# A change to a kernel

A Trainium2 kernel in Tile for eight cores. Each change is traced through the code before it is run; then its result is given, and at the end why.

## The inputs

From the reference program:

~~~python
D_MODEL = 1024
BATCH = 1
SEQ = 256
DEPTH = 2
D_MIX = D_MODEL
D_A = D_MIX // 4
H_A = 4
HD_A = D_A // H_A
CHUNK = 128
D_B = D_MIX // 2
H_B = 4
DH_B = D_B // (2 * H_B)
D_C = D_MIX // 4
G_C = 4
GD_C = D_C // G_C
POOL_WINDOWS = (2, 4, 8, 16)
D_IN = 2 * D_A + 3 * D_B + D_C
Q_BLOCK = 128
NUM_BUCKETS = 32
MAX_EXACT = NUM_BUCKETS // 2
MAX_DISTANCE = 128
D_FF = 2816
N_EXPERTS = 8
TOP_K = 2
D_FF_EXPERT = 3584
N_DENSE = (DEPTH + 1) // 2
N_MOE = DEPTH // 2
ALPHA = (2 * DEPTH) ** 0.25
BETA = (8 * DEPTH) ** -0.25
EPS = 1e-5
kernel_name = "hybrid_gmlp_diffattn_pool_moe_deepnorm"
F32 = jnp.float32
_drawn_inputs = setup_float32
def setup_float32(seed: int = 0) -> dict:
    key = jax.random.key(0)
    ks = jax.random.split(key, 24)
    nrm = lambda k, shape, sc: jax.random.normal(k, shape, F32) * sc
    return {
        "x": nrm(ks[0], (BATCH, SEQ, D_MODEL), 1.0),
        "w_in": nrm(ks[1], (DEPTH, D_MODEL, D_IN), D_MODEL ** -0.5),
        "w_out": nrm(ks[2], (DEPTH, D_MIX, D_MODEL), BETA * D_MIX ** -0.5),
        "gmlp_ws": nrm(ks[3], (DEPTH, H_A, CHUNK, CHUNK), CHUNK ** -0.5),
        "gmlp_bs": 1.0 + nrm(ks[4], (DEPTH, H_A, CHUNK), 0.02),
        "lam_q1": nrm(ks[5], (DEPTH, DH_B), 0.1),
        "lam_k1": nrm(ks[6], (DEPTH, DH_B), 0.1),
        "lam_q2": nrm(ks[7], (DEPTH, DH_B), 0.1),
        "lam_k2": nrm(ks[8], (DEPTH, DH_B), 0.1),
        "diff_subln_g": 1.0 + nrm(ks[9], (DEPTH, 2 * DH_B), 0.02),
        "rel_bias": nrm(ks[10], (NUM_BUCKETS, H_B), 0.5),
        "pool_w": nrm(ks[11], (DEPTH, G_C, GD_C, GD_C), GD_C ** -0.5),
        "pool_scale": 1.0 + nrm(ks[12], (DEPTH, D_C), 0.1),
        "ln1_g": 1.0 + nrm(ks[13], (DEPTH, D_MODEL), 0.02),
        "ln1_b": nrm(ks[14], (DEPTH, D_MODEL), 0.02),
        "ln2_g": 1.0 + nrm(ks[15], (DEPTH, D_MODEL), 0.02),
        "ln2_b": nrm(ks[16], (DEPTH, D_MODEL), 0.02),
        "ffn_w1": nrm(ks[17], (N_DENSE, D_MODEL, D_FF), D_MODEL ** -0.5),
        "ffn_w3": nrm(ks[18], (N_DENSE, D_MODEL, D_FF), D_MODEL ** -0.5),
        "ffn_w2": nrm(ks[19], (N_DENSE, D_FF, D_MODEL), BETA * D_FF ** -0.5),
        "router_w": nrm(ks[20], (N_MOE, D_MODEL, N_EXPERTS), D_MODEL ** -0.5),
        "moe_w1": nrm(ks[21], (N_MOE, N_EXPERTS, D_MODEL, D_FF_EXPERT), D_MODEL ** -0.5),
        "moe_w3": nrm(ks[22], (N_MOE, N_EXPERTS, D_MODEL, D_FF_EXPERT), D_MODEL ** -0.5),
        "moe_w2": nrm(ks[23], (N_MOE, N_EXPERTS, D_FF_EXPERT, D_MODEL), BETA * D_FF_EXPERT ** -0.5),
    }
def setup_float32(seed=0):
    import zlib
    import numpy as np
    out = dict(_drawn_inputs(seed))
    spreads = {}
    factors = {'gmlp_bs': 26.165, 'lam_q1': 2.706, 'diff_subln_g': 7.128, 'pool_scale': 3.912}
    for name, (base, spread) in spreads.items():
        noise = np.random.default_rng([zlib.crc32(name.encode()), seed]).standard_normal(out[name].shape)
        drawn = base * np.exp(spread * noise) if base else spread * noise
        out[name] = __import__('jax').numpy.asarray(drawn.astype(out[name].dtype))
    for name, factor in factors.items():
        out[name] = (out[name] * factor).astype(out[name].dtype)
    return out
def setup_inputs():
    return {k: jnp.asarray(v).astype(jnp.bfloat16) for k, v in setup_float32(0).items()}
~~~

## The kernel

This version passes the check below. Parts that the changes do not touch are left out, as marked.

~~~python
import math
import numpy as np
import ml_dtypes
from concourse import mybir, bass
BF = mybir.dt.bfloat16
F32 = mybir.dt.float32
U32 = mybir.dt.uint32
I32 = mybir.dt.int32
ACT = mybir.ActivationFunctionType
ALU = mybir.AluOpType
AX = mybir.AxisListType
ALPHA = 4.0 ** 0.25
EPS = 1e-5
# ... lines 14 to 24 left out
        "pool_scale": (None, HEAD),
        "ffn_w1": (None, None, ALL8),
        "ffn_w3": (None, None, ALL8),
        "ffn_w2": (None, ALL8, None),
        "moe_w1": (None, None, None, ALL8),
        "moe_w3": (None, None, None, ALL8),
        "moe_w2": (None, None, ALL8, None),
    }
def _bucket(d):
    if d < 16:
        return d
    v = 16 + int(math.log(np.float32(d) / 16) / math.log(128 / 16) * 16)
    return min(v, 31)
def _tables():
    cst = np.zeros((128, 7, 128), np.float32)
    cst[:, 0] = np.eye(128)
    cst[:, 1] = np.eye(128)[::-1]
    cst[:, 2] = 1.0 / 1024
    cst[:, 3] = 1.0 / 128
# ... lines 44 to 49 stand in the diff
        for j in range(256):
            d = 127 - j
            oh[c, _bucket(d) if d >= 0 else 32, 0, j] = 1
            d = 255 - j
            oh[c, _bucket(d) if c == 1 else 32, 1, j] = 1
    pm = np.zeros((8, 128, 2, 128), np.float32)
    for pid in range(8):
        h, c = divmod(pid, 2)
        w = (2, 4, 8, 16)[h]
        for t in range(128):
            tg = t + 128 * c
            cnt = min(tg + 1, w)
            for sg in range(tg - cnt + 1, tg + 1):
                if sg >= 128 * c:
                    pm[pid, sg - 128 * c, 0, t] += 1.0 / cnt
                else:
                    pm[pid, sg, 1, t] += 1.0 / cnt
            pm[pid, t, 0, t] -= 1.0
    b = ml_dtypes.bfloat16
    return cst.astype(b), oh.astype(b), pm.astype(b)
def kernel(tc, ins, outs):
    nc = tc.nc
    out = outs[0]
    V, S, T, G, Q = nc.vector, nc.scalar, nc.tensor, nc.gpsimd, nc.sync
# ... lines 74 to 82 left out
    with st:
        wp = st.enter_context(tc.sbuf_pool(name="wp", bufs=1))
        sp = st.enter_context(tc.sbuf_pool(name="sp", bufs=1))
        EW = 7168 + 4096
        mega = wp.tile([128, 8, EW], BF, name="mega")
        def carve(e, lo, n, pat, **kw):
            return mega[:, e, lo:lo + n].rearrange(pat, **kw)
        early = [0]
        def E(shape, dt=BF):
            n = int(np.prod(shape[1:])) * (2 if dt == F32 else 1)
            lo = early[0]
            early[0] = lo + (n + 15) // 16 * 16
            assert early[0] <= EW
            a = mega[0:shape[0], 7, lo:lo + n]
            if dt == F32:
                a = a.bitcast(F32)
            names = "bcdefg"[:len(shape) - 1]
            return a.rearrange(f"p ({' '.join(names)}) -> p {' '.join(names)}", **dict(zip(names, shape[1:]))) if len(shape) > 2 else a
# ... lines 101 to 105 left out
        wo = [carve(6, 7680, 2048, "p (k n) -> p k n", k=2), wo1[:]]
        cst = wp.tile([128, 7, 128], BF, name="cst")
        S.dma_start(out=cst[:], in_=cst_d[:, :, :])
        ident, anti, o1024, o128, tri, ones, tri8 = (cst[:, i, :] for i in range(7))
        rel = wp.tile([33, 1], BF, name="rel")
        V.memset(rel[32:33, :], NEG)
        S.dma_start(out=rel[0:32, :], in_=ins["rel_bias"][:, :])
        oh = E([33, 512], BF)
        S.dma_start(out=oh[:], in_=oh_d[bass.ds(cc_, 1), :, :, :].rearrange("o p a b -> (o p) (a b)"))
        x_own = E([128, 1024], BF)
        Q.dma_start(out=x_own[:], in_=ins["x"][0, bass.ds(cc_ * 128, 128), :])
        x_oth = E([128, 1024], BF)
        Q.dma_start(out=x_oth[:], in_=ins["x"][0, bass.ds(128 - cc_ * 128, 128), :])
        GRP = ((0, 128, 512), (128, 128, 1024), (512, 64, 256), (448, 64, 0), (256, 128, 1536), (384, 64, 2048))
        def load_wi(l, lo, hi):
            src = ins["w_in"][l, :, :].rearrange("(k p) n -> p k n", p=128)
            return [Q.dma_start(out=wi[l][:, :, off:off + n], in_=src[:, :, bass.ds(hh * n + base, n)]) for off, n, base in GRP[lo:hi]]
        load_wi(0, 0, 2)
        held = load_wi(0, 2, 6)
        lnrow = E([66, 128], BF)
        for i, n in enumerate(("ln1_g", "ln1_b", "ln2_g", "ln2_b")):
            S.dma_start(out=lnrow[16 * i:16 * i + 16, :], in_=ins[n][:, :].rearrange("l (k p) -> (l k) p", p=128))
        S.dma_start(out=lnrow[64:66, :], in_=ins["diff_subln_g"][:, :])
        lamt = E([1, 4, 128], BF)
        for i, n in enumerate(("lam_q1", "lam_k1", "lam_q2", "lam_k2")):
            G.dma_start(out=lamt[:, i, :], in_=ins[n][:, :].rearrange("l d -> (l d)").rearrange("(o n) -> o n", o=1))
        wsn = E([128, 2, 128], BF)
        S.dma_start(out=wsn[:], in_=ins["gmlp_ws"][:, 0, :, :].rearrange("l t s -> t l s"))
        bsr = E([1, 2, 128], BF)
        G.dma_start(out=bsr[:], in_=ins["gmlp_bs"][:, :, :].rearrange("l o t -> o l t"))
        pm = E([128, 2, 128], BF)
        G.dma_start(out=pm[:], in_=pm_d[bass.ds(pid, 1), :, :, :].rearrange("o p a b -> (o p) a b"))
        pw = E([64, 2, 64], BF)
        G.dma_start(out=pw[:], in_=ins["pool_w"][:, 0, :, :].rearrange("l c d -> c l d"))
        psr = wp.tile([128, 2], BF, name="psr")
        G.dma_start(out=psr[64:128, :], in_=ins["pool_scale"][:, :].rearrange("l d -> d l"))
        def load_wo(l):
            w = ins["w_out"][l, :, :]
            held.append(Q.dma_start(out=wo[l][0:64, 0, :], in_=w[bass.ds(hh * 64, 64), :]))
            held.append(Q.dma_start(out=wo[l][64:128, 0, :], in_=w[bass.ds(hh * 64 + 768, 64), :]))
            held.append(Q.dma_start(out=wo[l][:, 1, :], in_=w[bass.ds(hh * 128 + 256, 128), :]))
        x_tok = E([32, 1024], BF)
        for c in range(2):
            held.append(Q.dma_start(out=x_tok[16 * c:16 * c + 16, :], in_=ins["x"][0, bass.ds(pid * 16 + 128 * c, 16), :]))
        load_wo(0)
        held.append(Q.dma_start(out=f1, in_=ins["ffn_w1"][0, :, :].rearrange("(k p) n -> p k n", p=128)))
        held.append(Q.dma_start(out=f3, in_=ins["ffn_w3"][0, :, :].rearrange("(k p) n -> p k n", p=128)))
        held.append(Q.dma_start(out=f2[:, 0:2, :], in_=ins["ffn_w2"][0, 0:256, :].rearrange("(k p) n -> p k n", p=128)))
        held.append(Q.dma_start(out=f2[0:96, 2, :], in_=ins["ffn_w2"][0, 256:352, :]))
        rw = wp.tile([128, 8, 8], BF, name="rw")
        S.dma_start(out=rw[:], in_=ins["router_w"][0, :, :].rearrange("(k p) n -> p k n", p=128))
# ... lines 157 to 159 left out
        def pump(n, after=None):
            for i in range(min(n, len(pending))):
# ... lines 162 to 166 left out
                issued.append(d)
        def later(out, in_):
            pending.append(lambda: Q.dma_start(out=out, in_=in_))
        def load_moe(e):
            w13 = carve(e, 0, 7168, "p (k j n) -> p k j n", k=8, j=2)
            for j, n in enumerate(("moe_w1", "moe_w3")):
# ... lines 173 to 175 left out
            w2 = mega[:, e, 7168:EW].rearrange("p (k n) -> p k n", k=4)
# ... lines 177 to 181 left out
        for off, n, base in GRP:
            later(wi[1][:, :, off:off + n], src[:, :, bass.ds(hh * n + base, n)])
        src = ins["w_out"][1, :, :]
        later(wo[1][0:64, 0, :], src[bass.ds(hh * 64, 64), :])
        later(wo[1][64:128, 0, :], src[bass.ds(hh * 64 + 768, 64), :])
        later(wo[1][:, 1, :], src[bass.ds(hh * 128 + 256, 128), :])
# ... lines 188 to 190 left out
        pp = ps1.enter_context(tc.psum_pool(name="pp", bufs=2))
        def P(shape, dt=F32, tag="a"):
            return pp.tile(shape, dt, name=f"ps_{tag}", tag=tag)
        onesr = E([1, 128], BF)
        V.memset(onesr[:], 1.0)
        onesf = E([1, 128], F32)
        V.memset(onesf[:], 1.0)
        epst = wp.tile([128, 1], F32, name="epst")
        V.memset(epst[:], EPS)
        junk = wp.tile([1, 8], F32, name="junk")
        nosync = mybir.DependencyInfo(mybir.DependencyClass.NoSync, mybir.DependencyReason.DATA)
        ORDER = {mybir.EngineType.PE, mybir.EngineType.Activation, mybir.EngineType.DVE}
        LI = [0.8 - 0.6 * math.exp(-0.3 * l) for l in range(2)]
        def rsqrt(o, i):
            a = S.activation(o, i, ACT.Sqrt, bias=epst[0:o.shape[0]])
            V.reciprocal(o, o)
            return a
        def warm(f, x):
            S.activation(junk[0:1, 0:1], x, f, bias=epst[0:1], scale=0.0)
# ... lines 210 to 212 left out
        nlam = wp.tile([128, 2], F32, name="nlam")
        prm = wp.tile([128, 66], F32, name="prm")
        gq = wp.tile([128, 2], F32, name="gq")
        prm4 = prm[:, 0:64].rearrange("p (n l k) -> p n l k", n=4, l=2)
        psc = wp.tile([128, 2], F32, name="psc")
        wsT = E([128, 2, 128], BF)
        resid = sp.tile([128, 8, 2, 16], F32, name="resid0", tag="xf")
        lneg = wp.tile([1, 2], F32, name="lneg")
        bt = E([128, 2, 128])
        bvec = E([1, 512], BF)
        xT = sp.tile([128, 8, 256], BF, name="xT", tag="xT")
        def turn_x(b, xt):
            for half in range(2):
                pt = P([128, 4, 128], BF, "t")
                for k in range(4):
                    T.transpose(pt[:, k, :], xt[:, (half * 4 + k) * 128:(half * 4 + k + 1) * 128], ident)
                V.tensor_copy(out=xT[:, half * 4:half * 4 + 4, b * 128:b * 128 + 128], in_=pt[:])
        def bias_table():
            pb = P([1, 512], F32, "a")
            T.matmul(pb[:], lhsT=rel[:], rhs=oh[:], start=True, stop=True)
            V.tensor_copy(out=bvec[:], in_=pb[:])
            for i in range(2):
                row = bvec[0:1, i * 256:i * 256 + 128]
                d = Q.dma_start(out=bt[:, i, :], in_=bass.AP(row.tensor, row.offset, [list(row.ap[0]), [1, 128], [1, 128]]))
            for h in held:
                tc.add_manual_dep(h.ins, d.ins.name, nosync, reason="bias first")
        def lam_sums():
            lprod = E([1, 2, 128], F32)
            V.tensor_tensor(lprod[:], lamt[:, 0::2, :], lamt[:, 1::2, :], ALU.mult)
            lsum = wp.tile([1, 4], F32, name="lsum")
            V.tensor_reduce(out=lsum[:], in_=lprod[:].rearrange("o a (l d) -> o (a l) d", l=2), axis=AX.X, op=ALU.add)
            S.activation(lexp[:], lsum[:], ACT.Exp)
            V.tensor_tensor(lneg[:], lexp[:, 2:4], lexp[:, 0:2], ALU.subtract)
            for l in range(2):
                V.tensor_scalar(lneg[:, l:l + 1], lneg[:, l:l + 1], -LI[l], None, ALU.add)
        def params():
            plam = P([128, 2], F32, "b")
            T.matmul(plam[:], lhsT=onesf[:], rhs=lneg[:], start=True, stop=True)
            V.tensor_copy(out=nlam[:], in_=plam[:])
            pln = P([128, 66], BF, "p")
            T.transpose(pln[:], lnrow[:], ident[0:66, 0:66])
            pws = P([128, 2, 128], BF, "p")
            for l in range(2):
                T.transpose(pws[:, l, :], wsn[:, l, :], ident)
            def copies():
                V.tensor_copy(out=prm[:], in_=pln[:])
                for l in range(2):
                    V.tensor_scalar(gq[:, l:l + 1], prm[:, 64 + l:65 + l], 1.0 - LI[l], None, ALU.mult)
                V.tensor_copy(out=psc[64:128, :], in_=psr[64:128, :])
                V.tensor_copy(out=wsT[:], in_=pws[:])
# ... lines 263 to 268 stand in the diff
                T.transpose(ptc[:, k, :, :].rearrange("p c t -> p (c t)"), x_tok[:, k * 128:k * 128 + 128], ident[0:32, 0:32])
            S.copy(out=resid[:], in_=ptc[:])
        def allgather(src, dst, pat):
            with tc.collective(replica_groups=GROUPS, shared_outs=[dst], sems=1) as cc:
                inc = cc.remote_dma_broadcast_einops(dst, src, remote_sem=cc.sems[0], repeat=pat)
                cc.wait_inc(cc.sems[0], inc, acquire=[dst])
        def alltoall(src, dst, pat):
            with tc.collective(replica_groups=GROUPS, shared_outs=[dst], sems=1) as cc:
                inc = cc.remote_dma_broadcast_einops(dst, src, remote_sem=cc.sems[0], rearrange=pat)
                cc.wait_inc(cc.sems[0], inc, acquire=[dst])
        qz = []
        for l in range(2):
            z = E([128, 2, 128])
            G.memset(z[:], 0.0)
            qz.append(z)
        early[0] += 512
        mark = early[0]
        def mix(l, xT):
            w = wi[l]
            def projT(off, n, ntok, tag):
                p = P([n, ntok], F32, tag)
                for k in range(8):
                    T.matmul(p[:], lhsT=w[:, k, off:off + n], rhs=xT[:, k, 0:ntok], start=(k == 0), stop=(k == 7))
                return p
            qT = qz[l]
            kT = E([128, 256], BF)
            uT = E([64, 128], F32)
            va = E([128, 64], F32)
            if l == 0:
                warm(ACT.Gelu, epst[0:1])
                turn_x(0, x_own)
                bias_table()
            pq = projT(0, 128, 128, "a")
            V.tensor_scalar(qT[0:64, 0, :], pq[0:64, :], 0.125, None, ALU.mult)
            S.activation(qT[64:128, 1, :], pq[64:128, :], ACT.Copy, scale=0.125)
            if l == 0:
                turn_x(1, x_oth)
            pk = projT(128, 128, 256, "a")
            V.tensor_copy(out=kT[:], in_=pk[:])
            pva = P([128, 64], F32, "b")
            for k in range(8):
                T.matmul(pva[:], lhsT=xT[:, k, 0:128], rhs=w[:, k, 512:576], start=(k == 0), stop=(k == 7))
            S.activation(va[:], pva[:], ACT.Gelu)
            pu = projT(448, 64, 128, "b")
            S.activation(uT[:], pu[:], ACT.Gelu)
# ... lines 314 to 394 stand in the diff
            with tc.manual_schedule(engines=ORDER):
                fo = mix(l, xT)
            rc = sp.tile([128, 8, 8, 16], BF, name=f"rm{l}", tag="rc")
            alltoall(fo[:].rearrange("p s k t -> p s (k t)"), rc[:].rearrange("p r k t -> p r (k t)"), "R p S t -> S p R t")
            pr = P([128, 2, 8, 16], F32, "b")
            for h in range(4):
                mm = T.matmul(pr[:].rearrange("p c k t -> p (c k t)"), lhsT=ident, rhs=rc[:, 2 * h:2 * h + 2, :, :].rearrange("p c k t -> p (c k t)"), start=(h == 0), stop=(h == 3))
            pump(PUMP[l][0], mm)
            return lnorm(pr[:].rearrange("p c k t -> p k c t"), res, 0, l)
        def lnorm(h, res, which, l):
            with tc.manual_schedule(engines=ORDER):
# ... lines 406 to 429 stand in the diff
            g = prm4[:, which, l, :].rearrange("p (k o) -> p k o", o=1).to_broadcast([128, 8, 32])
            b = prm4[:, which + 1, l, :].rearrange("p (k o) -> p k o", o=1).to_broadcast([128, 8, 32])
            V.tensor_tensor(t[:], t[:], g, ALU.mult)
            V.tensor_tensor(t[:], t[:], rstd[:].rearrange("p (o n) -> p o n", o=1).to_broadcast([128, 8, 32]), ALU.mult)
            xn = sp.tile([128, 8, 32], BF, name="xn", tag="xn")
            V.tensor_tensor(xn[:], t[:], b, ALU.add)
            xf = sp.tile([128, 8, 2, 16], F32, name="xf", tag="xf")
            G.tensor_tensor(xf[:].rearrange("p k c t -> p k (c t)"), t[:], b, ALU.add)
            return xn, xf
        def gather(xn, n):
            xA = sp.tile([128, 8, 8, 32], BF, name="xA" + n, tag="xA")
            allgather(xn[:].rearrange("p k t -> p (k t)"), xA[:].rearrange("p r k t -> p r (k t)"), "R p f -> S p R f")
            return xA
        def reduce_partials(fo):
            rc = sp.tile([128, 8, 256], BF, name="fr", tag="rc")
            alltoall(fo[:].rearrange("p s k t -> p s (k t)"), rc[:], "R p S t -> S p R t")
            pr = P([128, 8, 2, 16], F32, "a")
            for k in range(8):
                mm = T.matmul(pr[:].rearrange("p k c t -> p (k c t)"), lhsT=ident, rhs=rc[:, k, :], start=(k == 0), stop=(k == 7))
# ... lines 449 to 452 left out
        hT = sp.tile([128, 3, 256], BF, name="hT", tag="hT")
        for f in range(3):
            n = 128 if f < 2 else 96
            pab = P([128, 2, 256], F32, "a")
            for j, w in enumerate((f1, f3)):
# ... lines 458 to 461 left out
            th = sp.tile([128, 256], F32, name="th", tag="th")
            silu(th[0:n], pab[0:n, 0, :])
            V.tensor_tensor(hT[0:n, f, :], th[0:n], pab[0:n, 1, :], ALU.mult)
        warm(ACT.Sqrt, th[0:1, 0:1])
        fo = sp.tile([128, 8, 8, 32], BF, name="fo", tag="fo")
        for j2 in range(4):
            pf = P([128, 2, 8, 32], F32, "b")
# ... lines 469 to 473 left out
            (V.tensor_copy if j2 % 2 else S.copy)(out=fo[:, :, j2 * 2:j2 * 2 + 2, :], in_=pf[:].rearrange("p k s t -> p s k t"))
        pr = reduce_partials(fo)
        xn, res = lnorm(pr[:], res, 2, 0)
        x2 = gather(xn, "b")
        xT1 = sp.tile([128, 8, 256], BF, name="xT1", tag="xT")
        x25 = x2[:].rearrange("p r k (c t) -> p k r c t", c=2)
        cp = V.tensor_copy(out=xT1[:, :, 0:128].rearrange("p k (r t) -> p k r t", r=8), in_=x25[:, :, :, bass.ds(cc_, 1), :].rearrange("p k r o t -> p k r (o t)"))
        S.copy(out=xT1[:, :, 128:256].rearrange("p k (r t) -> p k r t", r=8), in_=x25[:, :, :, bass.ds(1 - cc_, 1), :].rearrange("p k r o t -> p k r (o t)"))
        pump(PUMP[0][3], cp)
        xn, res = mixer(1, xT1, res)
        xg = gather(xn, "c")
        x3 = sp.tile([128, 8, 256], BF, name="x3", tag="xT")
        cp = V.tensor_copy(out=x3[:, 0:5, :].rearrange("p k (r t) -> p k r t", r=8), in_=xg[:, :, 0:5, :].rearrange("p r k t -> p k r t"))
        S.copy(out=x3[:, 5:8, :].rearrange("p k (r t) -> p k r t", r=8), in_=xg[:, :, 5:8, :].rearrange("p r k t -> p k r t"))
        for e in range(8):
            G.memset(mega[0:64, e, 7168:8192], 0.0)
        pump(99, cp)
        plg = P([128, 2, 8], F32, "a")
# ... lines 492 to 494 left out
        lg = sp.tile([128, 2, 8], F32, name="lg")
        V.tensor_copy(out=lg[:], in_=plg[:])
        xn3 = sp.tile([128, 2, 8, 128], BF, name="xn3", tag="rc")
        for b in range(2):
            for half in range(2):
                pt = P([128, 4, 128], BF, "t")
                for k in range(4):
                    T.transpose(pt[:, k, :], x3[:, half * 4 + k, b * 128:b * 128 + 128], ident)
                S.copy(out=xn3[:, b, half * 4:half * 4 + 4, :], in_=pt[:])
        m8 = sp.tile([128, 2, 8], F32, name="m8")
        ix = sp.tile([128, 2, 8], U32, name="ix")
        for b in range(2):
            V.max(m8[:, b, :], lg[:, b, :])
            V.max_index(ix[:, b, :], m8[:, b, :], lg[:, b, :])
        ixf = sp.tile([128, 2, 2], F32, name="ixf")
        V.tensor_copy(out=ixf[:], in_=ix[:, :, 0:2])
        io256 = wp.tile([128, 256], BF, name="io256")
        G.iota(io256[:], pattern=[[1, 256]], base=0, channel_multiplier=0, allow_small_or_imprecise_dtypes=True)
        i8 = io256[:, 0:8].rearrange("p (o n) -> p o n", o=1).to_broadcast([128, 2, 8])
        e12 = sp.tile([128, 2, 2, 8], F32, name="e12")
        for j in range(2):
# ... lines 516 to 521 stand in the diff
        T.matmul(ppos[:, 1, :], lhsT=tri, rhs=sel[:, 1, :], start=False, stop=True)
# ... lines 523 to 608 stand in the diff
                        if c >= 3:
# ... lines 610 to 662 stand in the diff
        xn, _ = lnorm(pr[:], res, 2, 1)
        pt = P([32, 8, 128], BF, "t")
        for k in range(8):
            T.transpose(pt[:, k, :], xn[:, k, :], ident)
        xo = sp.tile([32, 1024], BF, name="xo", tag="rc")
        S.copy(out=xo[:], in_=pt[:].rearrange("p k n -> p (k n)"))
        oA = mega[0:32, 0, 0:8192].rearrange("p (r n) -> p r n", r=8)
        allgather(xo[:], oA, "R p f -> S p R f")
        for c in range(2):
            Q.dma_start(out=out[0, c * 128:c * 128 + 128, :].rearrange("(r t) n -> t r n", r=8), in_=oA[16 * c:16 * c + 16, :, :])
        ps2.close()
~~~

## The check

Each version is built for the chip and then run in the instruction-level simulator with its race detector on. The run must end, and the outputs must be finite and agree with the reference within bounds. A version can fail by a data race, a semaphore race, a deadlock, NaN or inf, wrong values, a read of memory that it has not written, or a refusal by the build. The simulator fills memory that was never written with NaN and refuses most reads of bytes that still belong to an earlier tile. Tile gives a tile its slot at its first write; tiles of one tag take their slots in the order in which the code first writes them, while other ready work may be reordered; a deadlock over slots is found when the kernel is built.

## Change 1, to the kernel above

~~~diff
--- before.py
+++ after.py
@@ -44,6 +44,7 @@
     cst[:, 4] = np.triu(np.ones((128, 128)), 1)
     cst[:, 5] = 1.0
     cst[:8, 6, 0:8] = np.triu(np.ones((8, 8)), 1)
+    cst[:, 6, 7] = 0.0
     cst[:8, 6, 8:16] = np.eye(8)
     oh = np.zeros((2, 33, 2, 256), np.float32)
     for c in range(2):
@@ -263,6 +264,11 @@
                 for l in range(2):
                     G.affine_select(out=wsT[:, l, :], in_=wsT[:, l, :], pattern=[[1, 128]], compare_op=ALU.is_ge, fill=0.0, base=0, channel_multiplier=-1)
             return copies
+        def busy(n):
+            if n:
+                pj = P([128, 512], F32, "p")
+                for _ in range(n):
+                    T.matmul(pj[:], lhsT=ident, rhs=cst[:, 0:4, :].rearrange("p a b -> p (a b)"), start=True, stop=True)
         def turn_tok():
             ptc = P([128, 8, 2, 16], BF, "t")
             for k in range(8):
@@ -314,81 +320,82 @@
             warm(ACT.Exp, uT[0:1, 0:1])
             if l == 0:
                 lam_sums()
-            pl = P([128, 2, 256], F32, "a")
+            pl = [P([128, 256], F32, "ab"[m]) for m in range(2)]
             for m in range(2):
-                T.matmul(pl[:, m, :], lhsT=qT[:, m, :], rhs=kT[:], start=True, stop=False)
-                T.matmul(pl[:, m, :], lhsT=anti, rhs=bt[:].rearrange("p a b -> p (a b)"), start=False, stop=True)
-            mx = E([128, 2], F32)
-            pe = E([128, 2, 256], BF)
-            sm = E([128, 2], F32)
+                T.matmul(pl[m][:], lhsT=qT[:, m, :], rhs=kT[:], start=True, stop=False)
+                T.matmul(pl[m][:], lhsT=anti, rhs=bt[:].rearrange("p a b -> p (a b)"), start=False, stop=True)
+            mx = [E([128, 1], F32) for m in range(2)]
+            pe = [E([128, 256], BF) for m in range(2)]
+            sm = [E([128, 1], F32) for m in range(2)]
+            bst = E([128, 6], F32)
+            mv = E([128, 2], F32)
+            V.bn_stats(bst[:], va[:])
+            V.bn_aggr(mv[:], bst[:])
             for m in range(2):
-                V.tensor_reduce(out=mx[:, m:m + 1], in_=pl[:, m, :], axis=AX.X, op=ALU.max)
-                V.tensor_scalar(mx[:, m:m + 1], mx[:, m:m + 1], -1.0, None, ALU.mult)
-                S.activation(pe[:, m, :], pl[:, m, :], ACT.Exp, bias=mx[:, m:m + 1], accum_out=sm[:, m:m + 1])
-            warm(ACT.Sqrt, sm[0:1, 1:2])
+                V.tensor_reduce(out=mx[m][:], in_=pl[m][:], axis=AX.X, op=ALU.max)
+                V.tensor_scalar(mx[m][:], mx[m][:], -1.0, None, ALU.mult)
+                S.activation(pe[m][:], pl[m][:], ACT.Exp, bias=mx[m][:], accum_out=sm[m][:])
             vv = E([128, 2, 192], BF)
-            pv = [P([128, 192], F32, "ab"[b]) for b in range(2)]
+            pv = [P([128, 192], F32, "p") for b in range(2)]
             for b in range(2):
                 for k in range(8):
                     T.matmul(pv[b][:], lhsT=xT[:, k, b * 128:b * 128 + 128], rhs=w[:, k, 256:448], start=(k == 0), stop=(k == 7))
-            bst = E([128, 6], F32)
-            V.bn_stats(bst[:], va[:])
-            mv = E([128, 2], F32)
-            V.bn_aggr(mv[:], bst[:])
+                (S.copy if b else V.tensor_copy)(out=vv[:, b, :], in_=pv[b][:])
+            warm(ACT.Sqrt, sm[1][0:1, 0:1])
             copies = params() if l == 0 else None
-            rc = E([128, 4], F32)
-            V.reciprocal(rc[:, 0:1], sm[:, 1:2])
-            V.scalar_tensor_tensor(rc[:, 1:2], sm[:, 0:1], nlam[:, l:l + 1], rc[:, 0:1], ALU.mult, ALU.mult)
+            rc = [E([128, 1], F32) for m in range(4)]
+            V.reciprocal(rc[0][:], sm[1][:])
+            V.scalar_tensor_tensor(rc[1][:], sm[0][:], nlam[:, l:l + 1], rc[0][:], ALU.mult, ALU.mult)
             at = E([128, 256], BF)
-            V.scalar_tensor_tensor(at[:], pe[:, 1, :], rc[:, 1:2], pe[:, 0, :], ALU.mult, ALU.add)
-            V.scalar_tensor_tensor(rc[:, 2:3], sm[:, 0:1], EPS, sm[:, 0:1], ALU.mult, ALU.mult)
+            V.scalar_tensor_tensor(at[:], pe[1][:], rc[1][:], pe[0][:], ALU.mult, ALU.add)
+            V.scalar_tensor_tensor(rc[2][:], sm[0][:], EPS, sm[0][:], ALU.mult, ALU.mult)
             pat_ = P([128, 2, 128], BF, "t")
             for b in range(2):
                 T.transpose(pat_[:, b, :], at[:, b * 128:b * 128 + 128], ident)
-            rsqrt(mv[:, 1:2], mv[:, 1:2])
-            S.copy(out=vv[:, 0, :], in_=pv[0][:])
-            V.tensor_copy(out=vv[:, 1, :], in_=pv[1][:])
             aT = E([128, 2, 128], BF)
             V.tensor_copy(out=aT[:], in_=pat_[:])
+            rsqrt(mv[:, 1:2], mv[:, 1:2])
             po = P([128, 128], F32, "a")
             for b in range(2):
                 T.matmul(po[:], lhsT=aT[:, b, :], rhs=vv[:, b, 0:128], start=(b == 0), stop=(b == 1))
-            yT = E([128, 2, 128], BF)
+            pc = P([64, 128], F32, "b")
+            for b in range(2):
+                T.matmul(pc[:], lhsT=vv[:, b, 128:192], rhs=pm[:, b, :], start=(b == 0), stop=(b == 1))
+            yT = [E([128, 128], BF) for i in range(2)]
             sq = E([128, 128], BF)
-            S.activation(sq[:], po[:], ACT.Square, accum_out=rc[:, 3:4])
-            S.activation(rc[:, 3:4], rc[:, 3:4], ACT.Sqrt, bias=rc[:, 2:3], scale=1.0 / 128)
+            S.activation(sq[:], po[:], ACT.Square, accum_out=rc[3][:])
+            S.activation(rc[3][:], rc[3][:], ACT.Sqrt, bias=rc[2][:], scale=1.0 / 128)
             if copies:
                 copies()
             vn = E([128, 64], BF)
             V.tensor_scalar(vn[:], va[:], mv[:, 0:1], mv[:, 1:2], ALU.subtract, ALU.mult)
-            V.reciprocal(rc[:, 3:4], rc[:, 3:4])
+            yc = E([64, 128], BF)
+            V.tensor_copy(out=yc[:], in_=pc[:])
+            V.reciprocal(rc[3][:], rc[3][:])
             on = E([128, 128], BF)
-            V.tensor_scalar(on[:], po[:], rc[:, 3:4], None, ALU.mult)
-            pc = P([64, 128], F32, "b")
-            for b in range(2):
-                T.matmul(pc[:], lhsT=vv[:, b, 128:192], rhs=pm[:, b, :], start=(b == 0), stop=(b == 1))
-            yc = E([64, 128], BF)
-            S.copy(out=yc[:], in_=pc[:])
-            psg = P([64, 128], F32, "b")
+            V.tensor_scalar(on[:], po[:], rc[3][:], None, ALU.mult)
+            psg = P([64, 128], F32, "p")
             T.matmul(psg[:], lhsT=onesr[:, 0:64], rhs=bsr[:, l, :], start=True, stop=False)
             T.matmul(psg[:], lhsT=vn[:], rhs=wsT[:, l, :], start=False, stop=True)
+            pc2 = P([128, 128], F32, "b")
+            T.matmul(pc2[64:128, :], lhsT=pw[:, l, :], rhs=yc[:], start=True, stop=True)
+            S.activation(yT[0][64:128, :], pc2[64:128, :], ACT.Copy, scale=psc[64:128, l:l + 1])
             pon = P([128, 128], BF, "t")
             T.transpose(pon[:], on[:], ident)
-            pc2 = P([128, 128], F32, "b")
-            T.matmul(pc2[64:128, :], lhsT=pw[:, l, :], rhs=yc[:], start=True, stop=True)
-            V.tensor_tensor(yT[0:64, 0, :], uT[:], psg[:], ALU.mult)
-            S.activation(yT[64:128, 0, :], pc2[64:128, :], ACT.Copy, scale=psc[64:128, l:l + 1])
-            V.tensor_scalar(yT[:, 1, :], pon[:], gq[:, l:l + 1], None, ALU.mult)
+            V.tensor_tensor(yT[0][0:64, :], uT[:], psg[:], ALU.mult)
+            V.tensor_scalar(yT[1][:], pon[:], gq[:, l:l + 1], None, ALU.mult)
             if l == 0:
                 turn_tok()
             fo = sp.tile([128, 8, 8, 16], BF, name=f"fm{l}", tag="fo")
-            ph = [P([128, 4, 8, 16], F32, "a") for half in range(2)]
-            for half in range(2):
-                for i in range(2):
+            ph = [P([128, 4, 8, 16], F32, "ab"[half]) for half in range(2)]
+            for i in range(2):
+                for half in range(2):
                     for kk in range(4):
                         k = half * 4 + kk
-                        T.matmul(ph[half][:, kk, :, :].rearrange("p s t -> p (s t)"), lhsT=wo[l][:, i, k * 128:k * 128 + 128], rhs=yT[:, i, :], start=(i == 0 and kk == 0), stop=(i == 1), skip_group_check=True)
-                (V.tensor_copy if half else S.copy)(out=fo[:, :, half * 4:half * 4 + 4, :], in_=ph[half][:].rearrange("p k s t -> p s k t"))
+                        T.matmul(ph[half][:, kk, :, :].rearrange("p s t -> p (s t)"), lhsT=wo[l][:, i, k * 128:k * 128 + 128], rhs=yT[i][:], start=(i == 0 and kk == 0), stop=(i == 1), skip_group_check=True)
+                    if i:
+                        (V.tensor_copy if half else S.copy)(out=fo[:, :, half * 4:half * 4 + 4, :], in_=ph[half][:].rearrange("p k s t -> p s k t"))
+            busy(4)
             return fo
         def mixer(l, xT, res):
             early[0] = mark
@@ -406,24 +413,29 @@
                 return lnorm_(h, res, which, l)
         def lnorm_(h, res, which, l):
             early[0] = mark
-            r = E([128, 8, 2, 16])
+            r = E([128, 8, 2, 16], F32)
             for c in range(2):
                 V.scalar_tensor_tensor(r[:, :, c, :], res[:, :, c, :], ALPHA, h[:, :, c, :], ALU.mult, ALU.add)
             r3 = r[:].rearrange("p k c t -> p k (c t)")
+            rb = E([128, 8, 32])
+            S.copy(out=rb[:], in_=r3)
             sq = E([128, 8, 32])
             V.tensor_tensor(sq[:], r3, r3, ALU.mult)
             pst = P([128, 2, 32], F32, "b")
-            for j, s in enumerate((r3, sq)):
+            for j, s in ((1, sq), (0, rb)):
                 for k in range(8):
                     T.matmul(pst[:, j, :], lhsT=o1024, rhs=s[:, k, :], start=(k == 0), stop=(k == 7))
+            busy(12 if (which, l) != (2, 1) else 0)
             m2 = sp.tile([128, 32], F32, name="m2", tag="m2")
-            S.activation(m2[:], pst[:, 0, :], ACT.Square)
+            mean = sp.tile([128, 32], F32, name="mean", tag="mean")
+            V.tensor_copy(out=mean[:], in_=pst[:, 0, :])
+            V.scalar_tensor_tensor(m2[:], mean[:], -1.0, mean[:], ALU.mult, ALU.mult)
             rstd = sp.tile([128, 32], F32, name="rstd", tag="rstd")
-            V.tensor_tensor(rstd[:], pst[:, 1, :], m2[:], ALU.subtract)
+            V.tensor_tensor(rstd[:], pst[:, 1, :], m2[:], ALU.add)
             V.tensor_scalar(rstd[:], rstd[:], 0.0, None, ALU.max)
             a = S.activation(rstd[:], rstd[:], ACT.Sqrt, bias=epst[:])
             t = E([128, 8, 32], F32)
-            V.tensor_tensor(t[:], r3, pst[:, 0:1, :].to_broadcast([128, 8, 32]), ALU.subtract)
+            V.tensor_tensor(t[:], r3, mean[:].rearrange("p (o n) -> p o n", o=1).to_broadcast([128, 8, 32]), ALU.subtract)
             V.reciprocal(rstd[:], rstd[:])
             if (which, l) != (2, 1):
                 warm({(0, 0): ACT.Silu, (2, 0): ACT.Gelu, (0, 1): ACT.Exp}[which, l], rstd[0:1, 0:1])
@@ -516,6 +528,19 @@
             V.tensor_tensor(e12[:, j, :, :], i8, ixf[:, :, j:j + 1].to_broadcast([128, 2, 8]), ALU.is_equal)
         sel = sp.tile([128, 2, 8], BF, name="sel")
         V.tensor_tensor(sel[:], e12[:, 0, :, :], e12[:, 1, :, :], ALU.add)
+        pct = P([8, 1], F32, "a")
+        for b in range(2):
+            T.matmul(pct[:], lhsT=sel[:, b, :], rhs=ones[:, 0:1], start=(b == 0), stop=(b == 1))
+        ctr = sp.tile([8, 128], BF, name="ctr")
+        V.tensor_copy(out=ctr[:], in_=pct[:].to_broadcast([8, 128]))
+        pO = P([128, 16], F32, "b")
+        T.matmul(pO[:], lhsT=ctr[:], rhs=tri8[0:8, 0:16], start=True, stop=True)
+        ebi = sp.tile([1, 16], I32, name="ebi")
+        V.tensor_scalar(ebi[:, 8:16], pO[0:1, 8:16], 1.0, None, ALU.max)
+        V.tensor_copy(out=ebi[:, 0:8], in_=pO[0:1, 0:8])
+        off = sp.tile([128, 8], F32, name="off")
+        V.tensor_copy(out=off[:], in_=pO[:, 0:8])
+        V.memset(off[:, 7:8], 512.0)
         ppos = P([128, 2, 8], F32, "a")
         T.matmul(ppos[:, 0, :], lhsT=tri, rhs=sel[:, 0, :], start=True, stop=True)
         T.matmul(ppos[:, 1, :], lhsT=ones, rhs=sel[:, 0, :], start=True, stop=False)
@@ -523,86 +548,81 @@
         pos = sp.tile([128, 2, 8], F32, name="pos")
         V.tensor_scalar(pos[:], sel[:], -1000.0, 1000.0, ALU.mult, ALU.add)
         V.tensor_tensor(pos[:], pos[:], ppos[:], ALU.add)
-        pct = P([8, 1], F32, "a")
-        for b in range(2):
-            T.matmul(pct[:], lhsT=sel[:, b, :], rhs=ones[:, 0:1], start=(b == 0), stop=(b == 1))
-        ctr = sp.tile([8, 128], BF, name="ctr")
-        V.tensor_copy(out=ctr[:], in_=pct[:].to_broadcast([8, 128]))
-        pO = P([128, 16], F32, "a")
-        T.matmul(pO[:], lhsT=ctr[:], rhs=tri8[0:8, 0:16], start=True, stop=True)
-        ebi = sp.tile([1, 16], I32, name="ebi")
-        V.tensor_copy(out=ebi[:, 0:8], in_=pO[0:1, 0:8])
-        V.tensor_scalar(ebi[:, 8:16], pO[0:1, 8:16], 1.0, None, ALU.max)
-        off = sp.tile([128, 8], F32, name="off")
-        V.tensor_copy(out=off[:], in_=pO[:, 0:8])
         dd = sp.tile([128, 2, 1], F32, name="dd")
         V.tensor_tensor(dd[:], m8[:, :, 1:2], m8[:, :, 0:1], ALU.subtract)
         S.activation(dd[:], dd[:], ACT.Exp)
         warm(ACT.Silu, dd[0:1, 0:1, 0])
         gg = sp.tile([128, 2, 2], F32, name="gg")
         G.tensor_scalar(gg[:, :, 0:1], dd[:], 1.0, None, ALU.add)
-        V.reciprocal(gg[:, :, 0:1], gg[:, :, 0:1])
-        G.tensor_tensor(gg[:, :, 1:2], dd[:], gg[:, :, 0:1], ALU.mult)
+        G.tensor_tensor(dd[:], dd[:], gg[:, :, 0:1], ALU.divide)
+        G.tensor_scalar(gg[:, :, 1:2], dd[:], 1.0, None, ALU.mult)
+        G.tensor_scalar(gg[:, :, 0:1], dd[:], -1.0, 1.0, ALU.mult, ALU.add)
         val = sp.tile([128, 2, 8], F32, name="val")
         G.tensor_tensor(val[:], pos[:], off[:].rearrange("p (o n) -> p o n", o=1).to_broadcast([128, 2, 8]), ALU.add)
         idx = sp.tile([128, 2, 2], F32, name="idx")
         for j in range(2):
             G.tensor_tensor(e12[:, j, :, :], e12[:, j, :, :], val[:], ALU.mult)
-        V.tensor_reduce(out=idx[:], in_=e12[:], axis=AX.X, op=ALU.add)
         PEe, ACe, DVe = mybir.EngineType.PE, mybir.EngineType.Activation, mybir.EngineType.DVE
         why = "counts of 256 tokens and their exclusive sums"
         _, cnt = nc.values_load_multi_w_load_instructions(ebi[:, 8:16], engines=[PEe, ACe, DVe], min_val=1, max_val=256, skip_runtime_bounds_check_because=why)
         _, ofs = nc.values_load_multi_w_load_instructions(ebi[:, 0:8], engines=[ACe, DVe], min_val=0, max_val=512, skip_runtime_bounds_check_because=why)
+        def shapes(eng, lists):
+            regs = [eng.shape_register(i) for i in range(len(lists))]
+            for i in range(0, len(lists), 4):
+                eng.move_shape(regs[i:i + 4], lists[i:i + 4])
+            return regs
+        sPE = shapes(T, [[(1, cnt[e])] for e in range(8)])
+        sV = shapes(V, [[(1, cnt[e]), (256, 2)] for e in range(8)])
+        sA_ = shapes(S, [[(1, cnt[e]), (256, 2)] for e in range(8)] + [[(1, cnt[e])] for e in range(8)])
+        sA = [(sA_[e], sA_[8 + e]) for e in range(8)]
+        def oh_of(e):
+            oh = sp.tile([128, 2, 256], BF, name="ohe", tag="ohe", bufs=2)
+            for b in range(2):
+                V.tensor_scalar(oh[:, b, :], io256[:], pos[:, b, e:e + 1], None, ALU.is_equal)
+            return oh
+        oh = oh_of(0)
+        V.tensor_reduce(out=idx[:], in_=e12[:], axis=AX.X, op=ALU.add)
+        idq = sp.tile([128, 6, 4], F32, name="idq")
+        for q in range(6):
+            G.tensor_scalar(idq[:, q, :], idx[:].rearrange("p j b -> p (j b)"), -128.0 * q, None, ALU.add)
         ps1.close()
-        def shapes(eng, base, lst):
-            regs = [eng.shape_register(base + i) for i in range(len(lst))]
-            eng.move_shape(regs, lst)
-            return regs
-        sPE, sA, sV = [], [], []
-        for e in range(8):
-            sPE.append(shapes(T, e, [[(1, cnt[e])]])[0])
-            sA.append(shapes(S, 2 * e, [[(1, cnt[e]), (256, 2)], [(1, cnt[e])]]))
-            sV.append(shapes(V, e, [[(1, cnt[e]), (256, 2)]]))
         yT = mega[:, 0, 0:6144].rearrange("p (d s) -> p d s", d=8)
-        ohg = mega[:, 0, 6144:7168].rearrange("p (b s) -> p b s", b=2)
-        gtb = mega[:, 1, 0:1024].rearrange("p (q t) -> p q t", q=4)
-        yN = mega[:, 1, 1024:3072].rearrange("p (i n) -> p i n", i=2)
-        o2 = mega[:, 1, 3072:4096].rearrange("p (b s) -> p b s", b=2)
+        ohg = mega[:, 0, 6144:7680].rearrange("p (b s) -> p b s", b=2)
+        gtb = mega[:, 1, 0:1536].rearrange("p (q t) -> p q t", q=6)
+        yN = mega[:, 1, 1536:3584].rearrange("p (i n) -> p i n", i=2)
+        o2 = mega[:, 0, 7680:8448]
         xgb = [sp.tile([128, 8, 256], BF, name=f"xg{i}", tag=t) for i, t in enumerate(("xT", "xA"))]
         hb = sp.tile([128, 2, 4, 256], BF, name="hb", tag="fo")
-        V.memset(hb[0:64, :, 0, :], 0.0)
+        G.memset(hb[0:64, :, 0, :], 0.0)
         th = sp.tile([128, 4, 256], BF, name="th2", tag="hT")
         G.memset(th[:], 0.0)
-        with tc.psum_pool(name="pu", bufs=1) as pup, tc.psum_pool(name="pg", bufs=2) as pgp, tc.psum_pool(name="pd", bufs=1) as pdp:
-            pas = [pup.tile([128, 2, 256], F32, name=f"pa{i}") for i in range(3)]
-            pys = [pdp.tile([128, 2, 256], F32, name=f"py{i}") for i in range(3)]
-            for p in pas + pys:
-                T.matmul(p[:].rearrange("p a b -> p (a b)"), lhsT=ident, rhs=xn3[:, 0, 0:4, :].rearrange("p k n -> p (k n)"), start=True, stop=True)
-            nu, nd = [0], [0]
-            def fetch(e):
-                oh = sp.tile([128, 2, 256], BF, name="ohe", tag="ohe", bufs=2)
-                for b in range(2):
-                    V.tensor_scalar(oh[:, b, :], io256[:], pos[:, b, e:e + 1], None, ALU.is_equal)
+        with tc.psum_pool(name="pb", bufs=1) as pbp:
+            B = [pbp.tile([128, 2, 256], F32, name=f"bank{i}") for i in range(8)]
+            def half_t(i):
+                return B[i][:].rearrange("p a b -> p (a b)").bitcast(BF).rearrange("p (d n) -> p d n", d=8)
+            def fetch(e, oh):
                 xg = xgb[e % 2]
                 for q in range(4):
-                    pt = pgp.tile([128, 2, 256], F32, name="pgx", tag="g")
+                    pt = B[3 + q % 2]
                     for kk in range(2):
                         for b in range(2):
                             T.matmul(pt[:, kk, :].shape_from_register(sPE[e]), lhsT=xn3[:, b, 2 * q + kk, :], rhs=oh[:, b, :].shape_from_register(sPE[e]), start=(b == 0), stop=(b == 1))
                     if q % 2:
                         S.activation(xg[:, 2 * q:2 * q + 2, :].shape_from_register(sA[e][0]), pt[:].shape_from_register(sA[e][0]), ACT.Copy)
                     else:
-                        V.tensor_copy(out=xg[:, 2 * q:2 * q + 2, :].shape_from_register(sV[e][0]), in_=pt[:].shape_from_register(sV[e][0]))
+                        V.tensor_copy(out=xg[:, 2 * q:2 * q + 2, :].shape_from_register(sV[e]), in_=pt[:].shape_from_register(sV[e]))
+            nu = [0]
             def up(e):
                 x = xgb[e % 2]
                 for g in range(4):
-                    pa = pas[nu[0] % 3]
+                    pa = B[nu[0] % 3 if e < 7 else g % 2]
                     nu[0] += 1
-                    for c in (2 * g, 2 * g + 1)[:2 if g < 3 else 1]:
+                    cs = (2 * g, 2 * g + 1)[:2 if g < 3 else 1]
+                    for c in cs:
                         for k in range(8):
                             lo = k * 896 + c * 128
                             T.matmul(pa[:, c % 2, :].shape_from_register(sPE[e]), lhsT=mega[:, e, lo:lo + 128], rhs=x[:, k, :].shape_from_register(sPE[e]), start=(k == 0), stop=(k == 7))
-                    for c in (2 * g, 2 * g + 1)[:2 if g < 3 else 1]:
+                    for c in cs:
                         for half in range(2 if c < 3 else (1 if c == 3 else 0)):
                             S.activation(th[64 - 64 * half:128 - 64 * half, c + half, :].shape_from_register(sA[e][1]), pa[64 * half:64 * half + 64, c % 2, :].shape_from_register(sA[e][1]), ACT.Silu)
                         lo = 64 if c == 3 else 0
@@ -610,53 +630,67 @@
                             V.tensor_tensor(hb[lo:128, e % 2, c - 3, :], th[lo:128, c - 3, :], pa[lo:128, c % 2, :], ALU.mult)
             def down(e):
                 for q in range(4):
-                    py = pys[nd[0] % 3]
-                    nd[0] += 1
+                    py = B[5 + q % 2] if e < 7 else B[(5, 0, 1, 7)[q]]
                     for i in range(2):
                         for f in range(4):
                             lo = 7168 + f * 1024 + (2 * q + i) * 128
                             T.matmul(py[:, i, :].shape_from_register(sPE[e]), lhsT=mega[:, e, lo:lo + 128], rhs=hb[:, e % 2, f, :].shape_from_register(sPE[e]), start=(f == 0), stop=(f == 3))
-                    dst = yT[:, 2 * q:2 * q + 2, bass.ds(ofs[e], 256)]
-                    if q % 2:
-                        S.copy(out=dst, in_=py[:])
-                    else:
-                        V.tensor_copy(out=dst, in_=py[:])
-            with tc.manual_schedule(engines={PEe}):
-                fetch(0)
-                for e in range(8):
-                    up(e)
-                    if e < 7:
-                        fetch(e + 1)
-                    down(e)
-            warm(ACT.Sqrt, hb[0:1, 0, 0, 0:1])
-            io = io256[:, 0:128]
-            for b in range(2):
-                for q in range(4):
-                    sl = slice(q * 128, q * 128 + 128)
-                    V.tensor_scalar(ohg[:, b, sl], io, idx[:, 0, b:b + 1], -128.0 * q, ALU.subtract, ALU.is_equal)
-                    V.tensor_scalar(o2[:, b, sl], io, idx[:, 1, b:b + 1], -128.0 * q, ALU.subtract, ALU.is_equal)
-                V.tensor_scalar(o2[:, b, :], o2[:, b, :], gg[:, b, 1:2], None, ALU.mult)
-                V.scalar_tensor_tensor(ohg[:, b, :], ohg[:, b, :], gg[:, b, 0:1], o2[:, b, :], ALU.mult, ALU.add)
-            for q2 in range(2):
-                pt = pgp.tile([128, 2, 2, 128], BF, name="pgt", tag="g")
-                for qq in range(2):
-                    for b in range(2):
-                        T.transpose(pt[:, qq, b, :], ohg[:, b, (2 * q2 + qq) * 128:(2 * q2 + qq + 1) * 128], ident)
-                V.tensor_copy(out=gtb[:, 2 * q2:2 * q2 + 2, :], in_=pt[:].rearrange("p q b t -> p q (b t)"))
-        with tc.psum_pool(name="pacc", bufs=1) as pacc, tc.psum_pool(name="ptr", bufs=2) as ptr:
-            acc = [pacc.tile([128, 2, 256], F32, name=f"acc{j}") for j in range(4)]
-            for q in range(4):
-                pt = ptr.tile([128, 8, 128], BF, name="pyt", tag="t")
+                    dst = yT[:, 2 * q:2 * q + 2, bass.ds(ofs[e], 256)] if e < 7 else yT[:, 2 * q:2 * q + 2, 512:768]
+                    (S.copy if q % 2 else V.tensor_copy)(out=dst, in_=py[:])
+            acc = [B[i] for i in (2, 3, 4, 6)]
+            def turn(q, bank):
+                pt = half_t(bank)
                 for d in range(8):
                     T.transpose(pt[:, d, :], yT[:, d, q * 128:q * 128 + 128], ident)
                 y = yN[:, q % 2, :]
                 S.copy(out=y[:, 0:512], in_=pt[:, 0:4, :].rearrange("p d n -> p (d n)"))
                 V.tensor_copy(out=y[:, 512:1024], in_=pt[:, 4:8, :].rearrange("p d n -> p (d n)"))
+            def combine(q):
+                y = yN[:, q % 2, :]
                 for j in range(8):
-                    T.matmul(acc[j // 2][:, j % 2, :], lhsT=y[:, j * 128:j * 128 + 128], rhs=gtb[:, q, :], start=(q == 0 and j % 2 == 0), stop=(q == 3 and j % 2 == 1), skip_group_check=True)
-            fo = sp.tile([128, 8, 8, 32], BF, name="fo2", tag="fo")
-            for j in range(4):
-                (V.tensor_copy if j % 2 else S.copy)(out=fo[:, :, j * 2:j * 2 + 2, :], in_=acc[j][:].rearrange("p k (s t) -> p s k t", s=8))
+                    T.matmul(acc[j // 2][:, j % 2, :], lhsT=y[:, j * 128:j * 128 + 128], rhs=gtb[:, q, :], start=(q == 0 and j % 2 == 0), stop=(q == 5 and j % 2 == 1), skip_group_check=True)
+            with tc.manual_schedule(engines=ORDER):
+                for b in B:
+                    T.matmul(b[:].rearrange("p a b -> p (a b)"), lhsT=ident, rhs=xn3[:, 0, 0:4, :].rearrange("p k n -> p (k n)"), start=True, stop=True)
+                fetch(0, oh)
+                for e in range(8):
+                    if e < 7:
+                        oh = oh_of(e + 1)
+                    if e == 7:
+                        turn(0, 7)
+                        turn(1, 5)
+                        combine(0)
+                        turn(2, 7)
+                        combine(1)
+                        turn(3, 5)
+                        combine(2)
+                        combine(3)
+                    up(e)
+                    if e == 7:
+                        warm(ACT.Sqrt, th[0:1, 0, 0:1])
+                    if e < 7:
+                        fetch(e + 1, oh)
+                    down(e)
+                    if e == 1:
+                        for b in range(2):
+                            for q in range(6):
+                                G.tensor_scalar(ohg[:, b, q * 128:q * 128 + 128], io256[:, 0:128], idq[:, q, b:b + 1], gg[:, b, 0:1], ALU.is_equal, ALU.mult)
+                                G.tensor_scalar(o2[:, q * 128:q * 128 + 128], io256[:, 0:128], idq[:, q, 2 + b:3 + b], gg[:, b, 1:2], ALU.is_equal, ALU.mult)
+                            G.tensor_tensor(ohg[:, b, :], ohg[:, b, :], o2, ALU.add)
+                    if e == 5:
+                        for q0, q1 in ((0, 4), (4, 6)):
+                            pt = half_t(7)
+                            for q in range(q0, q1):
+                                for b in range(2):
+                                    T.transpose(pt[:, 2 * (q - q0) + b, :], ohg[:, b, q * 128:q * 128 + 128], ident)
+                            V.tensor_copy(out=gtb[:, q0:q1, :], in_=pt[:, 0:2 * (q1 - q0), :].rearrange("p (q b) t -> p q (b t)", b=2))
+                turn(4, 5)
+                turn(5, 0)
+                combine(4)
+                combine(5)
+                fo = sp.tile([128, 8, 8, 32], BF, name="fo2", tag="fo")
+                for j in range(4):
+                    (V.tensor_copy if j % 2 else S.copy)(out=fo[:, :, j * 2:j * 2 + 2, :], in_=acc[j][:].rearrange("p k (s t) -> p s k t", s=8))
         ps2 = ExitStack()
         pp = ps2.enter_context(tc.psum_pool(name="pp2", bufs=2))
         pr = reduce_partials(fo)
~~~

### Trace

1. Hunks in order.
   - Tables: column 7 of `cst[:, 6]` becomes 0.
   - `busy(n)`: a PSUM tile of tag "p" and n unread matmuls.
   - `mix`: `pl`, `mx`, `pe`, `sm`, `rc`, `yT` are split into lists; `pv` and `psg` move to tag "p"; `ph` uses tags "a" and "b" with `i` outermost.
   - `lnorm_`: F32 `r`, bf16 copy `rb`, new `mean`, negated `m2`.
   - Router: counts come before `ppos`; `pO` moves to tag "b"; `off[:, 7:8]` is 512.
   - Gates: divide on GpSimd; `idq` added; shape registers moved in fours; `oh_of` split from `fetch`.
   - Experts: eight PSUM tiles `B`; 768 slots in `yT`; transposes and combination interleaved under `ORDER`.

2. Does the zeroed column damage offsets 0..6? `np.triu(...,1)` leaves column n as the sum of counts below n, and only column 7 is cleared; columns 8:16 are set to eye afterwards. `pO[:, 0:7]` are therefore the exclusive sums and `pO[:,7]` is 0. `off` is copied and then `V.memset(off[:, 7:8], 512.0)`, both on the Vector engine over one tile, so Tile orders them. `ctr` holds counts up to 256, exact in bf16. `ebi[7]` is 0, inside `min_val=0`, and expert 7's destination is the fixed `yT[:, ..., 512:768]`.

3. `mix`, tag "p" with two slots at l=0. First writes: `pv[0]`, `pv[1]`, `pln`, `pws`, `psg`, `pj`. `pln` waits for the Vector copy of `vv[:,0]` and `pws` for the Scalar copy of `vv[:,1]`; both stand before `params()`. `psg` waits for the `prm` copy in `copies()`, which precedes it, and `pj` for the `wsT` copy. Every wait points back in program order, so `ORDER` makes no cycle. At l=1 the order is `pv`, `pv`, `psg`, `pj`, closed by the `vv` copies.

4. Tags "a" and "b" at l=0. "b": `pva`, `pu`, `pl[1]`, `plam`, `pc`, `pc2`, `ph[1]`. Reuse waits are on Gelu `va`, Gelu `uT`, Exp 1, the `nlam` copy and the `yc` copy, all issued earlier. "a": `pb`, `pq`, `pk`, `pl[0]`, `po`, `ph[0]`; `po` needs the `kT` copy, and `ph[0]` needs Exp 0 and the max of `pl[0]`. The pool has tags a, b, t, p with two banks each: eight banks.

5. `ph` accumulation. Each half fills one 2 KiB bank (4·128 F32). At i=0, kk=0 the start flag clears the bank's bits; kk=1..3 find them clear and overwrite; i=1 adds, which is how the Trainium skill's PSUM page describes the bits. The halves lie in different banks, so the new interleaving cannot clear the other half. The copies run only under `if i:`.

6. Values in `mix`: `at` still uses `sm[0]*nlam/sm[1]`. `nlam` is written in `params()` before `rc[1]`; `psc`, `gq` and `wsT` are written in `copies()` before `psg` and the `yT` writes. `mv` is now written before the max and read at `rsqrt` and `vn`. `yT[0]` gets rows 0:64 from Vector and 64:128 from Scalar before the i=0 matmuls.

7. Early space in `mega[:,7]`. Printed allocations to the mark: oh 512, x 2048, lnrow 128, lamt 512, wsn 256, bsr 256, pm 256, pw 128, x_tok 1024, onesr 128, onesf 256, wsT 256, bt 256, bvec 512, qz 512, gap 512: 7552 elements. `mix` at l=0: kT, uT, va 640; lprod 512; mx 32; pe 512; sm 32; bst, mv 32; vv 384; rc 64; at, aT, yT 768; sq 128; vn 64; yc, on 256: 3424. The sum is 10976 of 11264; growth is 80 elements. Some lines that could call `E` are left out, so 288 elements is the printed margin. `lnorm_` takes 512+256+256+512 = 1536 and fits.

8. `lnorm_`: `rb` is written by Scalar before its matmuls. The second group's start clears bits for the bank holding the finished `j=1` sums, but not data. `m2 = -mean²`, so `rstd = E[x²] - mean²`. Each Vector instruction has at most one PSUM tensor. `busy(0)` at (2,1) allocates nothing, so the second pool keeps six banks.

9. Router and gates. `gg0` is first 1+d, then `dd = d/(1+d)`, `gg1 = dd`, `gg0 = 1-dd`: the two softmax weights. All operands are in SBUF on GpSimd, so the PSUM ban does not apply. Whether GpSimd accepts `ALU.divide` the Trainium skill does not say; nothing printed refutes it. `idq` columns are (j b): index b for j=0 and 2+b for j=1, as `ohg` and `o2` use them. `move_shape` receives four lists of equal rank per call; Scalar uses 16 registers, the same indices as before.

10. Name question: does `oh = oh_of(0)` break `bias_table`, which closes over `oh`? It runs only in `mix(0)`, long before the rebinding. Tag "ohe" has two buffers; `oh_of(e+1)` needs the slot of `oh` e-1, whose `fetch(e-1)` is already earlier on PE.

11. Banks by trip. e=0: `fetch(0)` on 3/4; `up(0)` takes `nu` 0..3, banks 0,1,2,0; `fetch(1)` 3/4; `down(0)` 5,6,5,6. e=5 adds bank 7 for `gtb`; its second round of transposes waits for the first Vector copy. e=6 uses the same sets. At e=7, `turn` uses 7,5,7,5, `combine` uses 2,3,4,6, `up(7)` uses 0,1,0,1, `down(7)` uses 5,0,1,7, then `turn(4,5)`, `turn(5,0)`. Nothing writes 2,3,4,6 between `combine(0)` and the final copies, so the sums survive. In `combine`, even j starts the bank and odd j finds clear bits.

12. Stale data: `down` copies all 256 columns although only `cnt` are fresh. Every bank is filled by the opening ident matmuls. At e=7, banks 5 and 7 hold bf16 pairs from full-bank transposes; read as F32 the upper half supplies the exponent, so finite bf16 gives finite F32. The `th` columns start from the memset. `xgb` is read only to `cnt`. Stale rows meet zeros in `gtb`.

13. `yT` coverage: `ofs` is at most 512, so a write ends at 768 = 6144/8. Each expert's tail is overwritten by the next; expert 6's tail past 512 is overwritten by expert 7. Unwritten columns hold expert 0's loaded weights, which are finite. `turn(0..3)` before `down(7)` reads only 0:512, where experts 0..6 put all their rows.

14. Overlays: `ohg` (6144:7680) and `o2` (7680:8448) sit on expert 0's weights, whose readers precede the e==1 block. `gtb` and `yN` (0:3584 of expert 1) are written from e=5 on, after `up(1)`. These are slices of the one tile `mega`, so Tile orders GpSimd writes behind PE reads. `yN[:, q%2]` is rewritten at `turn(2)` after `combine(0)`, and so on.

15. `fo2` shares tag "fo" with `hb`, whose last reader is `down(7)`; the old read by `warm` moved to `th`. No later line touches `hb`.

16. Weighing: no race, cycle or wrong value was traced. The riskiest new access is the early reading of `yT` at e=7 before expert 7 writes, closed by `off[:, 7:8]` being 512 together with the fixed 512:768 destination. Residual risk lies in builder rules for divide on GpSimd and the shape moves. The forecast is a pass.

Verdict before the run: it passes the check (chance of passing: 82 in 100).

### Result

The version was refused by the build.

~~~text
AssertionError: tensor_tensor on nc.gpsimd: divide with in0 dt.float32, in1 dt.float32 and out dt.float32 has no Pool-engine datapath: with a floating-point out the Pool engine runs only pow, or add, subtract and mult on floating-point inputs (neuron-cc: NCC_IBIR766 "the Pool engine only supports pow/add/subtract/mult for float TensorTensor", or NCC_IXCG966 / NCC_IXCG083 when in0 is a 32- or 64-bit integer); use nc.vector.tensor_tensor
~~~

## Trying a fix

The build refuses `G.tensor_tensor(dd[:], dd[:], gg[:, :, 0:1], ALU.divide)`: `dd` and `gg` are F32, and the message allows the Pool engine, for a floating-point output, only pow, or add, subtract and mult on floating-point inputs. Change 1 set this off by replacing the Vector reciprocal and GpSimd product with one divide. Step 9 left its acceptance open. At that line `gg0` holds 1+d, and the next two lines need `dd` = d/(1+d). A repair has to supply that quotient with legal operations. A Vector reciprocal of `gg0` in place, then a GpSimd mult into `dd`, uses only forms that the passing version already had and keeps the new `1 - dd` lines. The other printed `G.tensor_tensor` calls use add or mult; no second tensor divide is printed.

~~~diff
--- before.py
+++ after.py
@@ -555,5 +555,6 @@
         gg = sp.tile([128, 2, 2], F32, name="gg")
         G.tensor_scalar(gg[:, :, 0:1], dd[:], 1.0, None, ALU.add)
-        G.tensor_tensor(dd[:], dd[:], gg[:, :, 0:1], ALU.divide)
+        V.reciprocal(gg[:, :, 0:1], gg[:, :, 0:1])
+        G.tensor_tensor(dd[:], dd[:], gg[:, :, 0:1], ALU.mult)
         G.tensor_scalar(gg[:, :, 1:2], dd[:], 1.0, None, ALU.mult)
         G.tensor_scalar(gg[:, :, 0:1], dd[:], -1.0, 1.0, ALU.mult, ALU.add)
~~~

The divide is gone, and the reciprocal and product give the same gates within rounding; Tile orders the two engines over `gg` and `dd`. No tile, bank or early space is added. The refusal came before the expert section was built, so a second fault may show there: `G.tensor_scalar` with `ALU.is_equal` into bf16 slices, `move_shape` in fours, or the bitcast bank views. The traced order and bank reuse hold, so a pass is more likely than not. Chance of passing: 69 in 100.

The patched version passed the check.

The run confirms that the divide was what stopped the build, and that the bf16 `is_equal` writes, the grouped shape moves and the bank views that the forecast feared pass the check; the patched version was not run on a chip. The patch cures the fault and keeps the rest of the change. It gives up only the division on GpSimd. `V.tensor_tensor` with `ALU.divide`, which the message suggests, is untested.

## Why change 1 failed

The rule comes from the build's message: which arithmetic a Pool `tensor_tensor` may run depends on the engine, the operation and the dtypes, so no order of instructions could make this line legal. Before the change the division was a Vector reciprocal, and the GpSimd `tensor_tensor` that followed it only multiplied, so the rule was never touched.

On a chip. The build refuses this version, so no program exists and nothing reaches a chip.

The trace in hindsight. Step 9 reached the deciding line and let it go. It left open whether GpSimd accepts `ALU.divide` and took the lack of a refutation as leave to pass. Step 16 then listed the divide as residual risk, but forecast a pass.

The diff did offer a warning: it removed a `V.reciprocal` and moved the division to `G`, while the printed kernel's other float `G.tensor_tensor` calls use only add and mult. That shows an untried operation on that engine, though only the build rule decides it. Step 9's algebra for the weights is right, and the patched version keeps its last two lines.

Step 14 says `yN` is written from e=5 on; in the code e=5 writes `gtb`, and `turn` first writes `yN` at e=7. The overlay conclusion is unaffected, since both follow `up(1)` and `down(1)`. The run of the patched version showed no second fault.

To carry over. When a change moves floating-point arithmetic to GpSimd, check each `tensor_tensor` operation against what that engine runs: pow, add, subtract and mult, not divide. An operation whose legality stays open, and which the passing kernel never uses on that engine, should weigh heavily in the forecast.
